# A change to a kernel

A Trainium2 kernel in raw Bass. Each change is traced through the code before it is run; then its result is given, and at the end why.

## The inputs

From the reference program:

~~~python
D_MODEL = 1024
BATCH = 1
SEQ = 256
DEPTH = 1
RWKV_WIDTH = D_MODEL // 2
RWKV_HEAD = 64
RWKV_HEADS = RWKV_WIDTH // RWKV_HEAD
DECAY_RANK = 64
AAA_RANK = 64
GATE_RANK = 128
RWKV_SPLITS = (RWKV_WIDTH, 2 * RWKV_WIDTH, 3 * RWKV_WIDTH,
               3 * RWKV_WIDTH + DECAY_RANK, 3 * RWKV_WIDTH + DECAY_RANK + AAA_RANK)
N_RWKV_COLS = 3 * RWKV_WIDTH + DECAY_RANK + AAA_RANK + GATE_RANK
LNX_EPS = 64e-5
S5_WIDTH = D_MODEL // 2
S5_GROUP = 16
S5_GROUPS = S5_WIDTH // S5_GROUP
S5_STATE = 64
STEP_MIN = 1e-3
STEP_MAX = 1e-1
N_IN_COLS = N_RWKV_COLS + S5_WIDTH + 2 * D_MODEL
D_FF = 256 * ((8 * D_MODEL // 3 + 255) // 256)
CONV_WIDTH = 3
NORM_EPS = 1e-6
DEPTH_2 = 2
CTX_LEN = 256
GRID_W = 64
GLA_HEADS = 4
GLA_KEY = D_MODEL // 2
GLA_VAL = D_MODEL
GLA_DK = GLA_KEY // GLA_HEADS
GLA_DV = GLA_VAL // GLA_HEADS
GLA_GATE_RANK = 16
GLA_TAU = 16.0
GLA_CHUNK = 64
MLA_HEADS = D_MODEL // 128
MLA_Q_RANK = 3 * D_MODEL // 8
MLA_KV_RANK = D_MODEL // 4
MLA_NOPE = 128
def setup_inputs(seed=0):
    out = dict(first_inputs(seed))
    for name, value in second_inputs(seed + 1).items():
        if name != "x":
            out[name + "_2"] = value
    return out
def setup_inputs(seed=0):
    import zlib
    import numpy as np
    out = dict(_drawn_inputs(seed))
    spreads = {}
    factors = {'b_gate': 8.0,
     'rwkv_w2': 8.0,
     'rwkv_lnx_b': 4.528,
     's5_a_re': 8.0,
     's5_b_glu': 8.0,
     'ffn_conv_b': 3.477,
     'ctx_2': 8.0,
     'c_ctx_2': 8.0,
     'b_ada_2': 6.305,
     'b_in_2': 8.0,
     'gla_wa_f_2': 8.0,
     'gla_ba_f_2': 44.443,
     'gla_wa_b_2': 8.0,
     'gla_ba_b_2': 33.67,
     'gla_norm_g_2': 8.0,
     'mla_q_norm_2': 8.0,
     'mla_kv_norm_2': 8.0,
     'mla_wuq_2': 8.0,
     'mla_wukv_2': 6.327,
     'mla_wo_2': 6.447,
     'conv_dw_2': 2.856,
     'conv_db_2': 8.0,
     'conv_ln_g_2': 35.404,
     'conv_ln_b_2': 64.0,
     'ffn_db_2': 8.0}
    for name, (base, spread) in spreads.items():
        noise = np.random.default_rng([zlib.crc32(name.encode()), seed]).standard_normal(out[name].shape)
        drawn = base * np.exp(spread * noise) if base else spread * noise
        out[name] = __import__('jax').numpy.asarray(drawn.astype(out[name].dtype))
    for name, factor in factors.items():
        out[name] = (out[name] * factor).astype(out[name].dtype)
    return out
~~~

## The kernel

This version passes the check below. Parts that the changes do not touch are left out, as marked.

~~~python
from contextlib import ExitStack
import numpy as np
import concourse.bass as bass
from concourse import mybir
P = 128
F32 = mybir.dt.float32
U32 = mybir.dt.uint32
ALU = mybir.AluOpType
ACT = mybir.ActivationFunctionType
AX_X = mybir.AxisListType.X
D = 1024
DT = D // P
TX = 256
EPS = 1e-6
RW = 512
RH = 64
RT = RW // P
# ... lines 18 to 23 stand in the diff
FF1 = 2816
FT = FF1 // P
LAYERS = 2
GH, GDK, GDV = 4, 128, 256
LEVELS = 7
MH = 8
MLA_SCALE = (128 + 64) ** -0.5
ALPHA = (2.0 * LAYERS) ** 0.25
CW = 31
CPAD = (CW - 1) // 2
IN0 = dict(q=0, k=512, v=1024, r=2048, f=3072, b=3088, cq=3104, ckv=3488, kr=3744, ca=3808, cg=4832, gate=5856)
# ... lines 35 to 40 left out
SLAB = 8
# ... lines 42 to 60 left out
def shape_tables():
# ... lines 62 to 92 left out
    part = np.zeros((P, P))
    part[[64 * e + s for e in range(2) for s in swapped(64)], np.arange(P)] = 1
    return one, np.concatenate(mats + masks + [rope, twice.astype(np.float32), part.astype(np.float32)], 1)
ONE_NAMES = ["ident", "blk64", "low16 up16", "lowoff id64", "up64 upd64", "strips"]
# ... lines 97 to 142 left out
class Steps:
    def __init__(self, sem, table):
        self.sem, self.table, self.n = sem, table, 0
    def step(self, name=None):
        self.n += 1
        if name is not None:
            self.table[name] = (self.sem, self.n)
        return 1
def build(nc, t_in, out, known):
    table, stream, slab_last, job_of = {}, [], {}, {}
    ctx = ExitStack()
    with ctx:
        total = 53200
        sb = ctx.enter_context(nc.sbuf_tensor("sb", [P, total], F32))
        ps = ctx.enter_context(nc.psum_tensor("ps", [P, BANKS, 512], F32))
        sem = lambda n: ctx.enter_context(nc.semaphore(n))
        vector_steps, scalar_steps, pool_steps = sem("vector_steps"), sem("scalar_steps"), sem("pool_steps")
# ... lines 160 to 166 left out
        def alloc(*shape):
            n = int(np.prod(shape))
            a = sb[:, top[0]:top[0] + n]
            top[0] += n
            assert top[0] <= total, top[0]
            if len(shape) == 2:
                a = a.rearrange("p (a b) -> p a b", b=shape[1])
            elif len(shape) == 3:
                a = a.rearrange("p (a b c) -> p a b c", b=shape[1], c=shape[2])
            return a
# ... lines 177 to 179 left out
        C = {n: one[:, i, :] for i, n in enumerate(ONE_NAMES)}
        C["ones"] = alloc(P)
        for n in ONE_NAMES[2:5]:
            C[n.split()[0]], C[n.split()[1]] = C[n][:, 0:64], C[n][:, 64:128]
# ... lines 184 to 189 stand in the diff
            c = PCOL[(key, i)] if (key, i) in PCOL else PCOL[key + (i,)]
            return par[:, c:c + n]
        pe = act = ve = po = None
        names = dict(loaded, V=vector_steps, A=scalar_steps, G=pool_steps, T=tensor_jobs)
        T, A, V, G = (Steps(x, table) for x in "TAVG")
        def step_of(step):
            if not known:
                return tensor_jobs, 1
            return names[known[step][0]], known[step][1]
        def at(step):
            return step_of(step)[1]
        block = ctx.enter_context(nc.Block())
        xT = X[:, :, 0:TX]
# ... lines 203 to 271 left out
        H = alloc(DT, 512)
# ... lines 273 to 289 left out
        S = alloc(2, GH, GDV)
# ... lines 291 to 326 left out
        acc = lambda m: conv_slot[m][:, 0:512]
        top[0] = b2_mark + FT * 512 + 8 * (TX + 2) + 4 * 512
        lnS = alloc(512)
        lnq = alloc(2, 512)
        gtc = alloc(DT, 512)
# ... lines 332 to 343 left out
        def open_job(key, hold=False):
            while jobs[0] % BANKS in held:
                jobs[0] += 1
            b = jobs[0] % BANKS
            jobs[0] += 1
            if hold:
                held.add(b)
            if b in bank_job:
                pe.wait_ge(*step_of(("free", bank_job[b])))
            bank_job[b] = key
            job_of[key] = b
            return ps[:, b, :]
        open_slabs = []
        def close_job(key):
            for s in open_slabs:
                slab_last[s] = ("job", key)
            open_slabs.clear()
            return T.step(("job", key))
        def slab_done(ins, last):
            if open_slabs and not last:
                s = open_slabs.pop()
                slab_last[s] = ("slab", s)
                ins.then_inc(tensor_jobs, T.step(("slab", s)))
        def tile(name, l, r0, c):
            i = len(stream)
            stream.append((name, l, r0, c))
            s = i // SLAB
            if i % SLAB == 0:
                pe.wait_ge(slab_loaded[s % RING], 16 * (s // RING + 1))
            if i % SLAB == SLAB - 1:
                open_slabs.append(s)
            return ring[:, s % RING, i % SLAB, :]
# ... lines 376 to 386 left out
        def project(key, name, l, ms, kt, rhs, n, ready=None):
            o = open_job(key)
            for i, c in enumerate(ms):
                for k in range(kt):
                    if ready is not None and i == 0:
                        pe.wait_ge(*step_of(ready(k)))
                    w = tile(name, l, k * P, c)
# ... lines 394 to 399 stand in the diff
            o = open_job(key)
            for k in range(kt):
                ins = pe.matmul(o[:, 0:n], C[stat], src(k), start=(k == 0), stop=(k == kt - 1))
            ins.then_inc(tensor_jobs, close_job(key))
        def a_norm(tag, src, ready=None):
            for k in range(DT):
                if ready is not None:
                    act.wait_ge(*step_of(ready(k)))
                act.activation(tmp8[:, k, :], src[:, k, :], ACT.Square).then_inc(scalar_steps, A.step((tag, "sq", k)))
            a_rstd(tag)
        def both_tables():
            act.add_instruction(mybir.InstLoadActFuncSet(name=nc.get_next_instruction_name(), engine=mybir.EngineType.Activation, act_func_set_id=LN_EXP_SET))
        def a_rstd(tag):
            both_tables()
            act.wait_ge(tensor_jobs, at(("job", (tag, "ms"))))
            act.activation(rstd[:, 0, 0:TX], bank((tag, "ms"))[:, 0:TX], ACT.Ln, bias=eps_col[:, 0:1], scale=1.0 / D).then_inc(scalar_steps, A.step(("free", (tag, "ms"))))
            act.wait_ge(scalar_steps, A.n)
            act.activation(rstd[:, 0, 0:TX], rstd[:, 0, 0:TX], ACT.Exp, scale=-0.5).then_inc(scalar_steps, A.step((tag, "rstd")))
        def t_warm():
            pe.wait_ge(vector_steps, at("ones"))
            for _ in range(WARM):
                pe.matmul(ps[:, BANKS - 1, 0:P], C["ones"], C["ones"], start=True, stop=True)
        def t_norm(tag):
            o = open_job((tag, "ms"))
            for k in range(DT):
                pe.wait_ge(scalar_steps, at((tag, "sq", k)))
                ins = pe.matmul(o[:, 0:TX], C["ones"], tmp8[:, k, :], start=(k == 0), stop=(k == DT - 1))
            ins.then_inc(tensor_jobs, close_job((tag, "ms")))
        def v_norm(tag, src, dst, gain, resid=None):
# ... lines 429 to 439 left out
        def t_proj1(which, js):
            for j in js:
                c = (NRW if which == "u" else 0) + 2 * j * P
                project((which, j), "w_in", 0, [c, c + P], DT, lambda k: h[:, k, :], TX,
                        ready=(lambda k: ("n1", "n", k)) if (which, j) == ("u", 0) else None)
# ... lines 445 to 450 left out
                act.wait_ge(tensor_jobs, at(("job", (which, j))))
                act.copy(dst, bank((which, j)).rearrange("p (a b) -> p a b", b=TX)).then_inc(scalar_steps, A.step(("free", (which, j))))
        def a_gate1(j):
            act.wait_ge(tensor_jobs, at(("job", ("g", j))))
            for e in range(2):
                act.activation(gates[:, 2 * j + e, :], bank(("g", j))[:, e * TX:(e + 1) * TX], ACT.Sigmoid,
                                      bias=pc("b_gate", 2 * j + e)).then_inc(scalar_steps, A.step(("free", ("g", j)) if e else None))
# ... lines 458 to 471 left out
                    act.wait_ge(tensor_jobs, at(("job", (n, j))))
# ... lines 473 to 476 left out
                act.wait_ge(tensor_jobs, at(("job", ("zg", j))))
# ... lines 478 to 489 left out
            act.wait_ge(tensor_jobs, at(("job", ("ss", 1))))
# ... lines 491 to 542 left out
                ve.wait_ge(tensor_jobs, at(("job", ("ss", j))))
# ... lines 544 to 572 left out
                ve.wait_ge(tensor_jobs, at(("job", ("bo", j))))
# ... lines 574 to 593 left out
                    act.wait_ge(tensor_jobs, at(("job", ("tr", n, tt))))
# ... lines 595 to 621 left out
                    ve.wait_ge(tensor_jobs, at(("job", ("gr", n, e))))
# ... lines 623 to 655 left out
            act.wait_ge(tensor_jobs, at(("job", ("ch", s, e))))
# ... lines 657 to 660 left out
            ve.wait_ge(tensor_jobs, at(("job", ("ch", s, e))))
# ... lines 662 to 664 left out
                ve.tensor_tensor(flat(mats(e, res)), flat(mats(e, res)), o, ALU.add).then_inc(vector_steps, V.step(("free", ("ch", s, e))))
# ... lines 666 to 699 left out
                act.wait_ge(tensor_jobs, at(("job", ("w", e))))
# ... lines 701 to 704 left out
                act.wait_ge(tensor_jobs, at(("job", ("tat", q))))
# ... lines 706 to 710 left out
                act.wait_ge(tensor_jobs, at(("job", ("u0", e))))
# ... lines 712 to 764 left out
                    ve.wait_ge(tensor_jobs, at(("job", ("us", c))))
# ... lines 766 to 768 left out
                    ve.wait_ge(tensor_jobs, at(("job", ("su", c))))
# ... lines 770 to 780 left out
                act.wait_ge(tensor_jobs, at(("job", ("y", c))))
# ... lines 782 to 786 left out
                act.wait_ge(tensor_jobs, at(("job", ("yv", j))))
# ... lines 788 to 804 left out
                ve.wait_ge(tensor_jobs, at(("job", ("ym", j))))
# ... lines 806 to 943 left out
                act.wait_ge(tensor_jobs, at(("job", ("bt", g))))
# ... lines 945 to 950 left out
            ve.wait_ge(tensor_jobs, at(("job", ("bu", s))))
# ... lines 952 to 954 left out
            ve.tensor_tensor(fwd2, bu, sin, ALU.mult).then_inc(vector_steps, V.step(("free", ("bu", s))))
# ... lines 956 to 964 left out
                ve.wait_ge(tensor_jobs, at(("job", ("ys", s // 4 - 1))))
# ... lines 966 to 979 left out
            ve.wait_ge(tensor_jobs, at(("job", ("ys", m))))
# ... lines 981 to 993 left out
                act.wait_ge(tensor_jobs, at(("job", ("gl", j))))
# ... lines 995 to 1003 left out
        def t_merge1():
# ... lines 1005 to 1009 left out
            for j in range(4):
                project(("wo", j), "w_out", 0, [2 * j * P, (2 * j + 1) * P], DT, lambda k: mixin[:, k, :], TX,
                        ready=(lambda k: ("mi", k // 2)) if j == 0 else None)
# ... lines 1013 to 1021 left out
                ins.then_inc(tensor_jobs, close_job((tag, "ms")))
# ... lines 1023 to 1025 left out
                ve.wait_ge(tensor_jobs, at(("job", ("bs", j))))
# ... lines 1027 to 1031 left out
                ve.wait_ge(tensor_jobs, at(("job", ("br", j))))
# ... lines 1033 to 1037 left out
            act.wait_ge(tensor_jobs, at(("job", (job, j))))
# ... lines 1039 to 1046 left out
        def t_ffn1():
            for m in range(FT):
                project(("up", m), "ffn_w_up", 0, [m * P, (FT + m) * P], DT, lambda k: h[:, k, :], TX,
                        ready=(lambda k: ("n3", "n", k)) if m == 0 else None)
# ... lines 1051 to 1055 left out
            for j in range(4):
                project(("dn", j), "ffn_w_down", 0, [2 * j * P, (2 * j + 1) * P], FT, lambda k: u1[:, k, :], TX,
                        ready=(lambda k: ("u1", k)) if j == 0 else None)
# ... lines 1059 to 1061 left out
        def a_ffn1():
            for m in range(FT):
                e = m % 2
                act.wait_ge(tensor_jobs, at(("job", ("up", m))))
# ... lines 1066 to 1072 left out
                for g in range(2):
                    act.activation(zb[e][:, g, :], o[:, g, :], ACT.Identity, bias=pc("conv_b", g * FT + m),
                                          scale=pc(("conv_w", 2), g * FT + m)).then_inc(scalar_steps, A.step(("free", ("up", m)) if g else None))
# ... lines 1076 to 1079 left out
            act.wait_ge(tensor_jobs, at(("job", ("n3", "ms"))))
# ... lines 1081 to 1108 left out
        def t_ada(l, j):
# ... lines 1110 to 1113 left out
            for k in range(DT):
                w = tile4("w_ada_2", l, k * P, j * 512)
                q = 32 * (k % 4)
                ins = pe.matmul(o[q:q + 32, :], cond[:, k, c0:c0 + 32], w, start=(j == 0 and k < 4), stop=(j == ADA - 1 and k >= 4),
                                skip_group_check=True)
            ins.then_inc(tensor_jobs, close_job(("ada_group", l, j)))
        ada_done = [0]
        def more_ada(n=1):
            for _ in range(n):
                t_ada(ada_done[0] // ADA, ada_done[0] % ADA)
                ada_done[0] += 1
# ... lines 1125 to 1133 left out
            act.wait_ge(tensor_jobs, at(("job", ("ada_group", l, ADA - 1))))
            act.copy(mrow, bank(("ada", l))).then_inc(scalar_steps, A.step(("free", ("ada", l))))
        def v_ada_tr(l):
            ve.wait_ge(tensor_jobs, at(("job", ("adt", l))))
# ... lines 1138 to 1143 left out
            for part in range(2):
                a0 = (3 * part + 1) * DT
                ve.tensor_scalar(mod[:, l, a0:a0 + DT, :], mod[:, l, a0:a0 + DT, :], 1.0, None, ALU.add).then_inc(vector_steps, V.step(("mod", l)))
        def a_mod(l, part, n, ready):
            act.wait_ge(vector_steps, at(("mod", l)))
            for k in range(DT):
                act.wait_ge(*step_of(ready(k)))
                for c in range(n // TX):
                    act.activation(H[:, k, c * TX:(c + 1) * TX], X[:, k, c * TX:(c + 1) * TX], ACT.Identity,
                                   bias=mod[:, l, 3 * part * DT + k, c:c + 1],
                                   scale=mod[:, l, (3 * part + 1) * DT + k, c:c + 1]).then_inc(scalar_steps, A.step(("H", l, part, k)))
# ... lines 1155 to 1163 stand in the diff
            t_gate2(l, "c")
            for hf in range(2):
                o = [open_job(("v", l, hf, tt)) for tt in range(4)]
                for k in range(DT):
                    w = tile4("w_in_2", l, k * P, IN0["v"] + hf * 512)
                    for tt in range(4):
                        ins = pe.matmul(o[tt], H[:, k, tt * P:(tt + 1) * P], w, start=(k == 0), stop=(k == DT - 1), skip_group_check=True)
                        if tt == 3:
                            slab_done(ins, k == DT - 1)
                        if k == DT - 1:
                            ins.then_inc(tensor_jobs, T.step(("job", ("v", l, hf, tt))) if tt < 3 else close_job(("v", l, hf, tt)))
        def a_gla_in(l, n):
            for m in range(4):
                act.wait_ge(tensor_jobs, at(("job", ("k", l, m))))
                if m == 0:
                    act.wait_ge(vector_steps, at(("b2_free", l)))
                act.activation(kT[:, m, :], bank(("k", l, m)), ACT.Identity, bias=pc(("b_in", l, "k"), m)).then_inc(scalar_steps, A.step(("free", ("k", l, m))))
            act.wait_ge(tensor_jobs, at(("job", ("lr", l))))
            act.activation(lr, bank(("lr", l)), ACT.Identity, bias=pc(("b_in", l, "lr"), 0)).then_inc(scalar_steps, A.step(("free", ("lr", l))))
            a_gate2(l, "c")
        def v_gla_in(l, n):
            for m in range(4):
                ve.wait_ge(tensor_jobs, at(("job", ("q", l, m))))
# ... lines 1187 to 1189 left out
            ve.wait_ge(*step_of("loaded_rowsl%d" % l))
            for hf in range(2):
                for tt in range(4):
                    ve.wait_ge(tensor_jobs, at(("job", ("v", l, hf, tt))))
# ... lines 1194 to 1222 left out
                act.wait_ge(tensor_jobs, at(("job", ("gz", l, ph, d, i))))
# ... lines 1224 to 1253 left out
                ins.then_inc(tensor_jobs, close_job(("D", l, u, "cs"[w])))
# ... lines 1255 to 1269 left out
                    ins.then_inc(tensor_jobs, close_job(("at", l, u, j)))
# ... lines 1271 to 1274 left out
                ins.then_inc(tensor_jobs, close_job(("at", l, u, "d")))
# ... lines 1276 to 1280 left out
                ins.then_inc(tensor_jobs, close_job(("kt", l, u)))
# ... lines 1282 to 1290 left out
                    ins.then_inc(tensor_jobs, close_job(("S", l, u, w)))
# ... lines 1292 to 1334 left out
            act.wait_ge(tensor_jobs, at(("job", ("D", l, u, "c"))))
# ... lines 1336 to 1343 left out
                act.wait_ge(tensor_jobs, at(("job", ("D", l, u, "s"))))
# ... lines 1345 to 1356 left out
                act.wait_ge(tensor_jobs, at(("job", ("kt", l, u))))
# ... lines 1358 to 1393 left out
                    ve.wait_ge(tensor_jobs, at(("job", ("kt", l, u - 1))))
# ... lines 1395 to 1411 left out
                    po.wait_ge(tensor_jobs, at(("job", ("at", l, u - 1, 3))))
# ... lines 1413 to 1425 left out
                    ve.wait_ge(tensor_jobs, at(("job", ("at", l, u, lev // 2))))
# ... lines 1427 to 1433 left out
                ve.wait_ge(tensor_jobs, at(("job", ("at", l, u, "d"))))
# ... lines 1435 to 1441 left out
                    ve.wait_ge(tensor_jobs, at(("job", ("O", l, u, w))))
# ... lines 1443 to 1445 left out
                        ve.tensor_copy(dst, src).then_inc(vector_steps, V.step(("free", ("O", l, u, w))))
                    else:
                        ve.tensor_tensor(dst, dst, src, ALU.add).then_inc(vector_steps, V.step(("free", ("O", l, u, w))))
# ... lines 1449 to 1452 left out
                    ve.wait_ge(tensor_jobs, at(("job", ("S", l, u, w))))
# ... lines 1454 to 1490 left out
                act.wait_ge(tensor_jobs, at(("job", ("on", l, hd))))
# ... lines 1492 to 1497 left out
            act.wait_ge(tensor_jobs, at(("job", ("r", l, m))))
# ... lines 1499 to 1525 left out
            act.wait_ge(tensor_jobs, at(("job", ("gt", l, b, m))))
# ... lines 1527 to 1537 left out
                ve.wait_ge(tensor_jobs, at(("job", ("br2", l, b, m))))
# ... lines 1539 to 1572 left out
                act.wait_ge(tensor_jobs, at(("job", ("cq", l, m))))
                act.activation(cq[:, m, 0:n], bank(("cq", l, m))[:, 0:n], ACT.Identity, bias=pc(("b_in", l, "cq"), m)).then_inc(scalar_steps, A.step(("free", ("cq", l, m))))
            for m in range(2):
                act.wait_ge(tensor_jobs, at(("job", ("ckv", l, m))))
                act.activation(ckv[:, m, :], bank(("ckv", l, m)), ACT.Identity, bias=pc(("b_in", l, "ckv"), m)).then_inc(scalar_steps, A.step(("free", ("ckv", l, m))))
            act.wait_ge(tensor_jobs, at(("job", ("kr", l))))
# ... lines 1579 to 1583 left out
            act.wait_ge(tensor_jobs, at(("job", ("cqn", l))))
# ... lines 1585 to 1590 left out
            act.wait_ge(tensor_jobs, at(("job", ("ckvn", l))))
# ... lines 1592 to 1597 left out
        def rope(x, turned, key, name=None):
            cos, sin = two[:, TWO_ROPE:TWO_ROPE + TX], two[:, TWO_ROPE + TX:TWO_ROPE + 2 * TX]
            ve.wait_ge(tensor_jobs, at(("job", key)))
            ve.tensor_tensor(turned, bank(key)[:, 0:TX], sin, ALU.mult).then_inc(vector_steps, V.step(("free", key)))
# ... lines 1602 to 1648 left out
                act.wait_ge(tensor_jobs, at(("job", ("sc", l, hd - 2, n // P - 1))))
            act.wait_ge(tensor_jobs, at(("job", ("qn", l, hd))))
# ... lines 1651 to 1828 left out
        def v_taps(l, n, a, b):
            for t in range(a, b):
                m, j = t // CW * 2, t % CW
                ve.wait_ge(vector_steps, V.n)
                for e in range(2):
                    o_ = acc(m + e)[:, 0:n].rearrange("p (a b) -> p a b", b=TX)
                    s_ = hc(m + e)[:, 0:n // TX, j:j + TX]
                    if j == 0:
                        ve.tensor_scalar(o_, s_, pc(("conv_dw", l, j), m + e), pc(("conv_db", l), m + e), ALU.mult, ALU.add).then_inc(vector_steps, V.step())
# ... lines 1838 to 1840 left out
        def t_branch_c(l, n):
            for m in range(DT):
                if m == 1:
                    if l == 0:
                        more_ada()
                    t_ln_mean(("cl", l), n)
                if m == 4:
                    t_ln_var(("cl", l), n)
                project(("gt", l, 2, m), "w_in_2", l, [IN0["gate"] + 2 * D + m * P], DT, hr(n), n)
            for m in range(DT):
                project(("br2", l, 2, m), "conv_wo_2", l, [m * P], DT, lambda k: acc(k)[:, 0:n], n,
                        ready=(lambda k: ("csilu", l, k)) if m == 0 else None)
        def a_branch_c(l, n):
            for m in range(DT):
                if m == 2:
# ... lines 1856 to 1868 stand in the diff
            ins = pe.matmul(o[:, 0:n], C["ones"], lnS[:, 0:n], start=True, stop=True)
            ins.then_inc(tensor_jobs, close_job((tag, "mean")))
        def v_ln_sum(tag, buf, n, k):
            ve.wait_ge(vector_steps, V.n)
            if k == 1:
                ve.tensor_tensor(lnS[:, 0:n], buf(0)[:, 0:n], buf(1)[:, 0:n], ALU.add).then_inc(vector_steps, V.step((tag, "sum")))
# ... lines 1875 to 1912 stand in the diff
            ve.tensor_scalar(buf(k)[:, 0:n], buf(k)[:, 0:n], pc(gain, k), pc(beta, k), ALU.mult, ALU.add).then_inc(vector_steps, V.step((tag, "out", k)))
        def Xk(k):
            return X[:, k, :]
        def t_wout(l, n):
# ... lines 1917 to 1943 stand in the diff
                    t_ada_tr(1)
# ... lines 1945 to 1950 stand in the diff
                e = m % 2
                act.wait_ge(vector_steps, at(("z2pads", l)))
                if m >= 2:
                    act.wait_ge(vector_steps, at(("u2", l, m - 2)))
                for g in range(2):
                    key = ("fu", l, m) if n == TX else ("fu", l, m, g)
                    act.wait_ge(tensor_jobs, at(("job", key)))
                    o = bank(key)[:, g * TX:(g + 1) * TX] if n == TX else bank(key)
                    o = o.rearrange("p (a b) -> p a b", b=TX)
                    act.copy(z2[e][:, g, 0:c, 1:TX + 1], o).then_inc(scalar_steps, A.step())
                    act.activation(zb2[e][:, g, 0:n].rearrange("p (a b) -> p a b", b=TX), o, ACT.Identity,
                                          bias=pc(("ffn_db", l), g * FT + m), scale=pc(("ffn_dw", l, 1), g * FT + m)).then_inc(scalar_steps, A.step(("free", key)))
                table[("z2", l, m)] = table[("free", key)]
# ... lines 1964 to 1968 left out
        def a_silu2(l, n, m):
            act.wait_ge(vector_steps, at(("cz", l, m)))
            act.activation(zb2[m % 2][:, 0, 0:n], zb2[m % 2][:, 0, 0:n], ACT.Silu).then_inc(scalar_steps, A.step(("si", l, m)))
# ... lines 1972 to 2001 left out
        def _(tensor):
# ... lines 2003 to 2036 left out
            more_ada()
            t_merge1()
            more_ada()
            t_norm("n3")
            t_ffn1()
            for l in range(LAYERS):
                n = 512 if l == 0 else TX
                t_gla_in(l, n)
                t_gla(l)
                t_gla_out(l, n)
                t_branch(l, n, 0, "gla_wo_2", lambda k: O[:, k, 0:n], ahead=2, ready=lambda k: ("yo", l, k))
                t_mla(l, n)
# ... lines 2049 to 2061 stand in the diff
        def _(scalar):
            nonlocal act
            act = scalar
            act.wait_ge(vector_steps, at("consts"))
            a_norm("n1", xT, ready=lambda k: "loaded_x%d" % (k // 4))
# ... lines 2067 to 2085 left out
            a_merge1()
            a_norm("n3", xT, ready=lambda k: ("n2", "res", k))
            a_ffn1()
            for l in range(LAYERS):
                n = 512 if l == 0 else TX
# ... lines 2091 to 2098 stand in the diff
                a_branch(l, n, 0, gt)
# ... lines 2100 to 2111 stand in the diff
            ve = vector
            ve.memset(C["ones"], 1.0).then_inc(vector_steps, V.step("ones"))
            ve.memset(eps_col[:, 0:1], EPS).then_inc(vector_steps, V.step())
            ve.memset(eps_col[:, 1:2], LNX_EPS).then_inc(vector_steps, V.step())
            ve.memset(eps_col[:, 2:3], 1.0).then_inc(vector_steps, V.step("consts"))
# ... lines 2117 to 2149 left out
            table[("b2_free", 0)] = table[("n4", "res", DT - 1)]
            for l in range(LAYERS):
# ... lines 2152 to 2154 left out
                v_gla_out(l, n)
                v_branch(l, n, 0, gt, None)
                v_mla(l, n)
                v_branch(l, n, 1, gtm, gtmp)
                for k in range(DT):
# ... lines 2160 to 2170 stand in the diff
            nonlocal po
            po = gpsimd
            po.wait_ge(loaded["par"], at("loaded_par"))
            po.dma_start(flat(cond), t_in["cond"]).then_inc(loaded["cond"], 16)
            po.dma_start(flat_of(s5b), t_in["s5b"]).then_inc(loaded["s5"], 16)
# ... lines 2176 to 2179 left out
            po.dma_start(X[:, :, TX:512], t_in["ctx"]).then_inc(loaded["ctx"], 16)
            po.wait_ge(vector_steps, at(("b2_free", 0)))
            for l in range(LAYERS):
# ... lines 2183 to 2191 left out
        def _(sp):
# ... lines 2193 to 2202 left out
            sp.wait_ge(vector_steps, at((("l2", LAYERS - 1), "out", DT - 1)))
            sp.dma_start(out, X[:, :, 0:TX]).then_inc(out_stored, 16)
# ... lines 2205 to 2267 left out
def make(new, known, n_slabs):
    nc = new()
    shapes = dict(_SHAPES, w=(n_slabs, P, SLAB, P))
    t_in = {n: nc.dram_tensor(f"in_{n}", s, F32, kind="ExternalInput").ap() for n, s in shapes.items()}
    out = nc.dram_tensor("out_xt", (P, DT, TX), F32, kind="ExternalOutput").ap()
    stream, table = build(nc, t_in, out, known)
    return nc, stream, table
def kernel(**inputs):
# ... lines 2276 to 2278 left out
    _, stream, table = make(new, {}, 1024)
    nc, stream, _ = make(new, table, len(stream) // SLAB)
# ... lines 2281 to 2284 left out
~~~

## The check

Each version is built for the chip and then run in the instruction-level simulator with its race detector on. The run must end, and the outputs must be finite and agree with the reference within bounds. A version can fail by a data race, a semaphore race, a deadlock, NaN or inf, wrong values, a read of memory that it has not written, or a refusal by the build. The simulator fills memory that was never written with NaN and refuses most reads of bytes that still belong to an earlier tile.

## Change 1, to the kernel above

~~~diff
--- before.py
+++ after.py
@@ -18,6 +18,7 @@
 NRW = 3 * RW + 64 + 64 + 128
 NRT = NRW // P
 LNX_EPS = 64e-5
+PIVOT = 4
 LN_EXP_SET = 6
 LOG_DECAY = float(np.exp(-0.5))
 S5_TILES = 16
@@ -184,6 +185,7 @@
         mod = alloc(LAYERS, 48, 2)
         X = alloc(DT, 512)
         eps_col = alloc(4)
+        coef = alloc(LAYERS * 2, 2 * DT, 2)
         cond = alloc(DT, CONDW)
         base_top = top[0]
         def pc(key, i=0, n=1):
@@ -394,6 +396,17 @@
                     ins = pe.matmul(o[:, i * n:(i + 1) * n], w, rhs(k), start=(k == 0), stop=(k == kt - 1))
                     slab_done(ins, i == len(ms) - 1 and k == kt - 1)
             ins.then_inc(tensor_jobs, close_job(key))
+        def project_across(jobs_, name, l, kt, rhs, n, ready):
+            o = [open_job(key) for key, _ in jobs_]
+            for k in range(kt):
+                pe.wait_ge(*step_of(ready(k)))
+                for j, (key, ms) in enumerate(jobs_):
+                    for i, c in enumerate(ms):
+                        w = tile(name, l, k * P, c)
+                        ins = pe.matmul(o[j][:, i * n:(i + 1) * n], w, rhs(k), start=(k == 0 and i == 0), stop=(k == kt - 1), skip_group_check=True)
+                        slab_done(ins, k == kt - 1)
+                    if k == kt - 1:
+                        ins.then_inc(tensor_jobs, T.step(("job", key)) if j < len(jobs_) - 1 else close_job(key))
         def bank(key):
             return ps[:, job_of[key], :]
         def ones_sum(key, src, kt, n, stat="ones"):
@@ -1155,9 +1168,9 @@
         def hr(n):
             return lambda k: H[:, k, 0:n]
         def t_gla_in(l, n):
-            for m in range(4):
-                project(("k", l, m), "w_in_2", l, [IN0["k"] + m * P], DT, hr(512), 512,
-                        ready=(lambda k: ("H", l, 0, k)) if m == 0 else None)
+            project_across([(("k", l, m), [IN0["k"] + m * P]) for m in range(2)], "w_in_2", l, DT, hr(512), 512, lambda k: ("H", l, 0, k))
+            for m in range(2, 4):
+                project(("k", l, m), "w_in_2", l, [IN0["k"] + m * P], DT, hr(512), 512)
             project(("lr", l), "w_in_2", l, ["lr"], DT, hr(512), 512)
             for m in range(4):
                 project(("q", l, m), "w_in_2", l, [IN0["q"] + m * P], DT, hr(n), n)
@@ -1856,13 +1869,14 @@
                     a_ln_sq(("cl", l), acc, n)
                 if m == 4:
                     a_ln_rs(("cl", l), n)
+                if m == DT - 1:
+                    for k in range(DT):
+                        act.wait_ge(vector_steps, at((("cl", l), "nrm", k)))
+                        act.activation(acc(k)[:, 0:n], acc(k)[:, 0:n], ACT.Silu, bias=pc(("conv_ln_b", l), k),
+                                              scale=pc(("conv_ln_g", l), k)).then_inc(scalar_steps, A.step(("csilu", l, k)))
                 act.wait_ge(tensor_jobs, at(("job", ("gt", l, 2, m))))
                 act.activation(gtc[:, m, 0:n], bank(("gt", l, 2, m))[:, 0:n], ACT.Sigmoid,
                                       bias=pc(("b_in", l, "gate"), 2 * DT + m)).then_inc(scalar_steps, A.step(("free", ("gt", l, 2, m))))
-            for k in range(DT):
-                act.wait_ge(vector_steps, at((("cl", l), "nrm", k)))
-                act.activation(acc(k)[:, 0:n], acc(k)[:, 0:n], ACT.Silu, bias=pc(("conv_ln_b", l), k),
-                                      scale=pc(("conv_ln_g", l), k)).then_inc(scalar_steps, A.step(("csilu", l, k)))
         def t_ln_mean(tag, n):
             pe.wait_ge(vector_steps, at((tag, "sum")))
             o = open_job((tag, "mean"))
@@ -1875,38 +1889,145 @@
             elif k > 1:
                 ve.tensor_tensor(lnS[:, 0:n], lnS[:, 0:n], buf(k)[:, 0:n], ALU.add).then_inc(vector_steps, V.step((tag, "sum")))
         def t_ln_var(tag, n):
+            pe.wait_ge(vector_steps, at((tag, "sqsum")))
             o = open_job((tag, "var"))
-            for k in range(DT):
-                pe.wait_ge(scalar_steps, at((tag, "sq", k)))
-                ins = pe.matmul(o[:, 0:n], C["ones"], lnq[:, k % 2, 0:n], start=(k == 0), stop=(k == DT - 1))
-                ins.then_inc(tensor_jobs, T.step((tag, "sqread", k)) if k < DT - 1 else close_job((tag, "var")))
+            pe.matmul(o[:, 0:n], C["ones"], lnS[:, 0:n], start=True, stop=True).then_inc(tensor_jobs, close_job((tag, "var")))
         def a_ln_sq(tag, buf, n):
             for k in range(DT):
                 act.wait_ge(vector_steps, at((tag, "cen", k)))
-                if k >= 2:
-                    act.wait_ge(tensor_jobs, at((tag, "sqread", k - 2)))
-                act.activation(lnq[:, k % 2, 0:n], buf(k)[:, 0:n], ACT.Square).then_inc(scalar_steps, A.step((tag, "sq", k)))
+                if k >= 3:
+                    act.wait_ge(vector_steps, at((tag, "sqread", k - 2)))
+                act.activation((lnq[:, k % 2] if k else lnS)[:, 0:n], buf(k)[:, 0:n], ACT.Square).then_inc(scalar_steps, A.step((tag, "sq", k)))
+        def v_ln_sqsum(tag, n, k):
+            ve.wait_ge(scalar_steps, at((tag, "sq", k)))
+            ve.wait_ge(vector_steps, V.n)
+            ve.tensor_tensor(lnS[:, 0:n], lnS[:, 0:n], lnq[:, k % 2, 0:n], ALU.add).then_inc(vector_steps, V.step((tag, "sqread", k)))
+            table[(tag, "sqsum")] = table[(tag, "sqread", k)]
         def a_ln_rs(tag, n):
             both_tables()
             act.wait_ge(tensor_jobs, at(("job", (tag, "var"))))
             act.activation(lnS[:, 0:n], bank((tag, "var"))[:, 0:n], ACT.Ln, bias=eps_col[:, 0:1], scale=1.0 / D).then_inc(scalar_steps, A.step(("free", (tag, "var"))))
             act.wait_ge(scalar_steps, A.n)
             act.activation(lnS[:, 0:n], lnS[:, 0:n], ACT.Exp, scale=-0.5).then_inc(scalar_steps, A.step((tag, "rs")))
-        def v_ln(tag, buf, n, gain=None, beta=None):
+        def v_ln(tag, buf, n):
             ve.wait_ge(vector_steps, V.n)
             ve.wait_ge(tensor_jobs, at(("job", (tag, "mean"))))
             for k in range(DT):
                 ve.scalar_tensor_tensor(out=buf(k)[:, 0:n], in0=bank((tag, "mean"))[:, 0:n], scalar=-1.0 / D, in1=buf(k)[:, 0:n],
                                                 op0=ALU.mult, op1=ALU.add).then_inc(vector_steps, V.step((tag, "cen", k)))
+                if k >= 3:
+                    v_ln_sqsum(tag, n, k - 2)
             table[("free", (tag, "mean"))] = table[(tag, "cen", DT - 1)]
+            for k in (DT - 2, DT - 1):
+                v_ln_sqsum(tag, n, k)
             ve.wait_ge(scalar_steps, at((tag, "rs")))
-            ve.wait_ge(vector_steps, V.n)
             for k in range(DT):
                 ve.tensor_tensor(buf(k)[:, 0:n], buf(k)[:, 0:n], lnS[:, 0:n], ALU.mult).then_inc(vector_steps, V.step((tag, "nrm", k)))
-                if gain is not None and k:
-                    v_affine(tag, buf, n, gain, beta, k - 1)
-            if gain is not None:
-                v_affine(tag, buf, n, gain, beta, DT - 1)
+            ve.wait_ge(vector_steps, V.n)
+        def t_ln_pivot(tag, n):
+            pe.wait_ge(vector_steps, at((tag, "sum")))
+            o = open_job((tag, "pivot"))
+            pe.matmul(o[:, 0:n], C["ones"], lnS[:, 0:n], start=True, stop=True).then_inc(tensor_jobs, close_job((tag, "pivot")))
+        def t_ln_close(tag, n, fill=None):
+            pe.wait_ge(vector_steps, at((tag, "rest")))
+            o = open_job((tag, "delta"))
+            pe.matmul(o[:, 0:n], C["ones"], lnS[:, 0:n], start=True, stop=False, skip_group_check=True)
+            pe.wait_ge(vector_steps, at((tag, "sqsum")))
+            ov = open_job((tag, "var"))
+            pe.matmul(ov[:, 0:n], C["ones"], lnq[:, 0, 0:n], start=True, stop=False, skip_group_check=True)
+            if fill is not None:
+                fill()
+            pe.wait_ge(vector_steps, at((tag, "cen", DT - 1)))
+            pe.matmul(o[:, 0:n], C["ones"], X[:, DT - 1, 0:n], start=False, stop=True, skip_group_check=True).then_inc(
+                tensor_jobs, T.step(("job", (tag, "delta"))))
+            pe.wait_ge(scalar_steps, at((tag, "sq", DT - 1)))
+            pe.matmul(ov[:, 0:n], C["ones"], gtc[:, DT - 1, 0:n], start=False, stop=True, skip_group_check=True).then_inc(
+                tensor_jobs, close_job((tag, "var")))
+        def a_ln_close(tag, n, nxt):
+            for k in range(DT):
+                act.wait_ge(vector_steps, at((tag, "cen", k)))
+                act.activation(gtc[:, k, 0:n], X[:, k, 0:n], ACT.Square).then_inc(scalar_steps, A.step((tag, "sq", k)))
+            both_tables()
+            act.wait_ge(tensor_jobs, at(("job", (tag, "delta"))))
+            act.activation(lnq[:, 1, 0:n], bank((tag, "delta"))[:, 0:n], ACT.Square, scale=1.0 / D).then_inc(scalar_steps, A.step((tag, "delta2")))
+            act.wait_ge(vector_steps, at((tag, "var")))
+            act.activation(lnS[:, 0:n], lnq[:, 1, 0:n], ACT.Ln, bias=eps_col[:, 0:1]).then_inc(scalar_steps, A.step())
+            act.wait_ge(scalar_steps, A.n)
+            act.activation(lnS[:, 0:n], lnS[:, 0:n], ACT.Exp, scale=-0.5).then_inc(scalar_steps, A.step((tag, "rs")))
+            if nxt is None:
+                return
+            a = coef[:, 2 * nxt[0] + nxt[1]]
+            for k in range(DT):
+                act.wait_ge(vector_steps, at((tag, "nrm", k)))
+                for c in range(n // TX):
+                    cols = slice(c * TX, (c + 1) * TX)
+                    act.activation(H[:, k, cols], X[:, k, cols], ACT.Identity, bias=a[:, DT + k, c:c + 1],
+                                   scale=a[:, k, c:c + 1]).then_inc(scalar_steps, A.step(("H", *nxt, k)))
+        def v_coef(l, part, gain, beta):
+            a = coef[:, 2 * l + part]
+            up = mod[:, l, (3 * part + 1) * DT:(3 * part + 2) * DT, :]
+            by = lambda key: pc(key, 0, DT).unsqueeze(2).to_broadcast([P, DT, 2])
+            ve.tensor_tensor(a[:, 0:DT, :], up, by(gain), ALU.mult).then_inc(vector_steps, V.step())
+            ve.tensor_tensor(a[:, DT:2 * DT, :], up, by(beta), ALU.mult).then_inc(vector_steps, V.step())
+            ve.wait_ge(vector_steps, V.n)
+            ve.tensor_tensor(a[:, DT:2 * DT, :], a[:, DT:2 * DT, :], mod[:, l, 3 * part * DT:(3 * part + 1) * DT, :], ALU.add).then_inc(vector_steps, V.step(("coef", l, part)))
+        def v_ln_close(l, n, jobname, gate, tag, gain, beta, nxt):
+            if nxt is not None:
+                v_coef(*nxt, gain, beta)
+            for m in range(DT):
+                ve.tensor_scalar(X[:, m, 0:n], X[:, m, 0:n], ALPHA, None, ALU.mult).then_inc(vector_steps, V.step())
+            ve.wait_ge(vector_steps, V.n)
+            def off_pivot(k):
+                ve.scalar_tensor_tensor(out=X[:, k, 0:n], in0=bank((tag, "pivot"))[:, 0:n], scalar=-1.0 / (PIVOT * P), in1=X[:, k, 0:n],
+                                                op0=ALU.mult, op1=ALU.add).then_inc(vector_steps, V.step((tag, "cen", k)))
+                table[("free", (tag, "pivot"))] = table[(tag, "cen", k)]
+            def off_mean(k):
+                ve.scalar_tensor_tensor(out=X[:, k, 0:n], in0=bank((tag, "delta"))[:, 0:n], scalar=-1.0 / D, in1=X[:, k, 0:n],
+                                                op0=ALU.mult, op1=ALU.add).then_inc(vector_steps, V.step((tag, "off", k)))
+                table[("free", (tag, "delta"))] = table[(tag, "off", k)]
+            for m in range(DT - 2):
+                v_resid(l, n, jobname, gate, m)
+                if m < PIVOT:
+                    v_ln_sum(tag, Xk, n, m)
+            ve.wait_ge(tensor_jobs, at(("job", (tag, "pivot"))))
+            ve.wait_ge(vector_steps, V.n)
+            for k in range(DT - 2):
+                off_pivot(k)
+            ve.wait_ge(vector_steps, V.n)
+            ve.tensor_tensor(lnS[:, 0:n], X[:, 4, 0:n], X[:, 5, 0:n], ALU.add).then_inc(vector_steps, V.step())
+            v_resid(l, n, jobname, gate, DT - 2)
+            ve.wait_ge(vector_steps, V.n)
+            off_pivot(DT - 2)
+            ve.wait_ge(vector_steps, V.n)
+            ve.tensor_tensor(lnS[:, 0:n], lnS[:, 0:n], X[:, DT - 2, 0:n], ALU.add).then_inc(vector_steps, V.step((tag, "rest")))
+            for k in range(1, DT - 1):
+                ve.wait_ge(scalar_steps, at((tag, "sq", k)))
+                ve.wait_ge(vector_steps, V.n)
+                ve.tensor_tensor(lnq[:, 0, 0:n], gtc[:, 0, 0:n] if k == 1 else lnq[:, 0, 0:n], gtc[:, k, 0:n], ALU.add).then_inc(vector_steps, V.step((tag, "sqsum")))
+            v_resid(l, n, jobname, gate, DT - 1)
+            ve.wait_ge(vector_steps, V.n)
+            off_pivot(DT - 1)
+            ve.wait_ge(tensor_jobs, at(("job", (tag, "delta"))))
+            ve.wait_ge(scalar_steps, at((tag, "delta2")))
+            off_mean(0)
+            ve.wait_ge(tensor_jobs, at(("job", (tag, "var"))))
+            ve.scalar_tensor_tensor(out=lnq[:, 1, 0:n], in0=bank((tag, "var"))[:, 0:n], scalar=1.0 / D, in1=lnq[:, 1, 0:n],
+                                            op0=ALU.mult, op1=ALU.subtract).then_inc(vector_steps, V.step((tag, "var")))
+            table[("free", (tag, "var"))] = table[(tag, "var")]
+            off_mean(1)
+            off_mean(2)
+            ve.wait_ge(scalar_steps, at((tag, "rs")))
+            for k in range(DT):
+                ve.wait_ge(vector_steps, at((tag, "off", k)))
+                ve.tensor_tensor(X[:, k, 0:n], X[:, k, 0:n], lnS[:, 0:n], ALU.mult).then_inc(vector_steps, V.step((tag, "nrm", k)))
+                if k + 3 < DT:
+                    off_mean(k + 3)
+                if nxt is None and k:
+                    v_affine(tag, Xk, n, gain, beta, k - 1)
+            for k in range(DT - 1 if nxt is None else 0, DT):
+                if nxt is not None:
+                    ve.wait_ge(scalar_steps, at(("H", *nxt, k)))
+                v_affine(tag, Xk, n, gain, beta, k)
             ve.wait_ge(vector_steps, V.n)
         def v_affine(tag, buf, n, gain, beta, k):
             ve.wait_ge(vector_steps, at((tag, "nrm", k)))
@@ -1917,27 +2038,25 @@
             for m in range(DT):
                 project(("wo2", l, m), "w_out_2", l, [m * P], DT, lambda k: Y[:, k, 0:n], n,
                         ready=(lambda k: ("Y", l, 2, k)) if m == 0 else None)
-        def v_resid(l, n, jobname, gate, tag):
-            for m in range(DT):
-                ve.tensor_scalar(X[:, m, 0:n], X[:, m, 0:n], ALPHA, None, ALU.mult).then_inc(vector_steps, V.step())
-            ve.wait_ge(vector_steps, V.n)
-            for m in range(DT):
-                ve.wait_ge(tensor_jobs, at(("job", (jobname, l, m))))
-                for c in range(n // TX):
-                    ve.scalar_tensor_tensor(out=X[:, m, c * TX:(c + 1) * TX], in0=bank((jobname, l, m))[:, c * TX:(c + 1) * TX],
-                                                    scalar=mod[:, l, gate * DT + m, c:c + 1], in1=X[:, m, c * TX:(c + 1) * TX],
-                                                    op0=ALU.mult, op1=ALU.add).then_inc(vector_steps, V.step(("free", (jobname, l, m)) if c == n // TX - 1 else None))
-                v_ln_sum(tag, Xk, n, m)
+                if m == PIVOT + 1:
+                    t_ln_pivot(("l1", l), n)
+        def v_resid(l, n, jobname, gate, m):
+            ve.wait_ge(tensor_jobs, at(("job", (jobname, l, m))))
+            for c in range(n // TX):
+                ve.scalar_tensor_tensor(out=X[:, m, c * TX:(c + 1) * TX], in0=bank((jobname, l, m))[:, c * TX:(c + 1) * TX],
+                                                scalar=mod[:, l, gate * DT + m, c:c + 1], in1=X[:, m, c * TX:(c + 1) * TX],
+                                                op0=ALU.mult, op1=ALU.add).then_inc(vector_steps, V.step(("free", (jobname, l, m)) if c == n // TX - 1 else None))
         def t_ffn2(l, n):
             H_ready = lambda k: ("H", l, 1, k)
             for m in range(FT):
-                if n == TX:
-                    project(("fu", l, m), "ffn_wup_2", l, [m * P, (FT + m) * P], DT, hr(n), n,
-                            ready=H_ready if m == 0 else None)
+                if m == 0:
+                    project_across([(("fu", l, m), [m * P, (FT + m) * P])] if n == TX else [(("fu", l, m, g), [(g * FT + m) * P]) for g in range(2)],
+                                   "ffn_wup_2", l, DT, hr(n), n, H_ready)
+                elif n == TX:
+                    project(("fu", l, m), "ffn_wup_2", l, [m * P, (FT + m) * P], DT, hr(n), n)
                 else:
                     for g in range(2):
-                        project(("fu", l, m, g), "ffn_wup_2", l, [(g * FT + m) * P], DT, hr(n), n,
-                                ready=H_ready if (m, g) == (0, 0) else None)
+                        project(("fu", l, m, g), "ffn_wup_2", l, [(g * FT + m) * P], DT, hr(n), n)
                 if l == 0 and m % 2 and ada_done[0] < 2 * ADA:
                     more_ada()
                 if l == 0 and m == ADA_OUT + 1:
@@ -1945,6 +2064,8 @@
             for m in range(DT):
                 project(("fd", l, m), "ffn_wdown_2", l, [m * P], FT, lambda k: u2[:, k, 0:n], n,
                         ready=(lambda k: ("u2", l, k)) if m == 0 else None)
+                if m == PIVOT + 1:
+                    t_ln_pivot(("l2", l), n)
         def a_ffn2(l, n):
             c = n // TX
             for m in range(FT):
@@ -2049,13 +2170,9 @@
                 t_branch(l, n, 1, "mla_wo_2", lambda k: mO[:, k, 0:n], ahead=GATES_AHEAD)
                 t_branch_c(l, n)
                 t_wout(l, n)
-                t_ln_mean(("l1", l), n)
-                t_ln_var(("l1", l), n)
-                if l == 0:
-                    more_ada()
+                t_ln_close(("l1", l), n, more_ada if l == 0 else None)
                 t_ffn2(l, n)
-                t_ln_mean(("l2", l), n)
-                t_ln_var(("l2", l), n)
+                t_ln_close(("l2", l), n)
             while len(stream) % SLAB:
                 stream.append(None)
         @block.scalar
@@ -2091,8 +2208,6 @@
                 if l == 0:
                     act.wait_ge(loaded["ctx"], at("loaded_ctx"))
                     a_mod(l, 0, 512, lambda k: ("n4", "res", k))
-                else:
-                    a_mod(l, 0, 512, lambda k: (("l2", l - 1), "out", k))
                 a_gla_in(l, n)
                 a_gla(l)
                 a_gla_out(l, n)
@@ -2100,12 +2215,9 @@
                 a_mla(l, n)
                 a_branch(l, n, 1, gtm, first=2)
                 a_branch_c(l, n)
-                a_ln_sq(("l1", l), Xk, n)
-                a_ln_rs(("l1", l), n)
-                a_mod(l, 1, n, lambda k: (("l1", l), "out", k))
+                a_ln_close(("l1", l), n, (l, 1))
                 a_ffn2(l, n)
-                a_ln_sq(("l2", l), Xk, n)
-                a_ln_rs(("l2", l), n)
+                a_ln_close(("l2", l), n, (l + 1, 0) if l + 1 < LAYERS else None)
         @block.vector
         def _(vector):
             nonlocal ve
@@ -2160,11 +2272,9 @@
                     v_ln_sum(("cl", l), acc, n, k)
                 v_ln(("cl", l), acc, n)
                 v_branch(l, n, 2, gtc, gct)
-                v_resid(l, n, "wo2", 2, ("l1", l))
-                v_ln(("l1", l), Xk, n, ("ln1_g", l), ("ln1_b", l))
+                v_ln_close(l, n, "wo2", 2, ("l1", l), ("ln1_g", l), ("ln1_b", l), (l, 1))
                 v_ffn2(l, n)
-                v_resid(l, n, "fd", 5, ("l2", l))
-                v_ln(("l2", l), Xk, n, ("ln2_g", l), ("ln2_b", l))
+                v_ln_close(l, n, "fd", 5, ("l2", l), ("ln2_g", l), ("ln2_b", l), (l + 1, 0) if l + 1 < LAYERS else None)
                 table[("b2_free", l + 1)] = table[(("l2", l), "out", DT - 1)]
         @block.gpsimd
         def _(gpsimd):
~~~

### Trace

1. Hunks in order.
 - Constant `PIVOT = 4`.
 - `coef` adds 4·16·2 = 128 fp32 (512 B) per partition below `base_top`.
 - `project_across` opens several banks and loops k outermost.
 - `t_gla_in`: k jobs 0 and 1 go across.
 - `a_branch_c`: the Silu loop moves ahead of gate m=7.
 - The "cl" norm sums squares on Vector into `lnS` through `lnq`.
 - New `t_ln_pivot`, `t_ln_close`, `a_ln_close`, `v_coef`, `v_ln_close` use X, `lnS`, `lnq`, `gtc`, `coef`, H and banks pivot, delta, var.
 - `v_resid` becomes per tile; `t_wout` and the down projection issue the pivot sum after m=5; `t_ffn2` m=0 goes across.
 - The callers drop `a_mod` for l=1 and for part 1.

2. Space. 512 B more against `total = 53200` (212800 B). The sum of allocations stands largely in left-out lines, so it cannot be formed; `assert top[0] <= total` would stop the build. Left open, small.

3. `project_across`, PSUM bits. With n=256, one job and `ms` of two, k=0,i=0 has start and clears the whole bank's bits; k=0,i=1 has no start and writes columns 256..511. Does it add to stale data? The Trainium skill's PSUM page says a matmul without `first_mm` overwrites where the bit is clear, and i=0 set bits only on columns 0..255. Then k=1..7 accumulate in both halves. With n=512 each job has its own bank and `start` at k=0. Correct.

4. Its counts. At k<7, `slab_done(ins, False)` pops a finished slab and increments. At k=7 nothing is popped; job j=0 takes `T.step(("job", key))`, the last takes `close_job`, which assigns all open slabs to itself. Each `T.step` is taken in PE program order and matmuls complete in that order, so the values match. The total number of tiles per pair is still 16, so any alignment needed by `tile4` later in the stream is unchanged. The stream order is recorded by the same calls.

5. "cl" norm. `cen` 0 allows sq0 into `lnS`; is PE still reading the sum there? Vector waited for job mean before cen0, so that is closed. At k=3 Vector issues cen3 and then sqsum(1): it waits for sq1 (hence sq0) and adds `lnq[1]`. sq2 writes `lnq[0]`; sq3 waits for sqread 1 before it rewrites `lnq[1]`. At k=7 comes sqsum(5), then 6 and 7. sq7 waits for sqread 5, issued right after cen7: no cycle. `sqsum` names sqread 7, and PE waits for it. Each sqsum's `V.n` wait covers the cen results before nrm, replacing the removed wait. nrm waits for rs, after the squares read `acc`. Closed.

6. Silu moved. At m=7 Act waits for nrm, which needs rs (Act, m=4) and var (PE, before gate 4). Gates 4..6 are drained by Act before that point. PE reaches gate 7, then `br2`, which waits for csilu; Act waits for no `br2` job. No cycle.

7. `v_ln_close`, first half. ALPHA on X, wait, resid 0..5, with `lnS` = X0+X1, +X2, +X3; `(tag,"sum")` ends at k=3. PE issues wo2 0..5, then pivot waits for that sum: Vector needs only jobs 0..3 for it. Vector then waits for pivot and subtracts pivot/512 from tiles 0..5. PE goes on with wo2 6 and 7 in other banks, so no bank is shared while read. `lnS = X4+X5` comes after the pivot job, so PE has read the old `lnS`. Tile 6 follows with a wait at each dependency; "rest" is then tiles 4+5+6.

8. Squares. Act squares X[k] into `gtc[:,k]` after cen k. Is `gtc` still read by `v_branch`? That is earlier on Vector, and cen k follows it. Does `gtc` lie under u2 in the second norm? `top[0] = b2_mark + FT * 512 + 8 * (TX + 2) + 4 * 512` places `lnS`, `lnq`, `gtc` past FT·512 and past z2 (2·2·2·258 = 8·258) and zb2 (4·512), as the printed indexing needs. Vector sums k=1..6 into `lnq[:,0]`, starting from `gtc[0]+gtc[1]`; sq1 implies sq0. Last name of "sqsum" is k=6.

9. Deadlock in the close. PE waits for rest, starts delta; waits for sqsum, starts var; runs the ada group; waits for cen7. Vector needs for cen7 only job 7, issued before the close, and sq1..6, which need cen1..6 already issued. Then delta closes, sq7 (Act, after cen7) closes var. The pivot bank is freed at cen7; any job wanting it waits on a step that comes without that job. `fill` comes before delta's end, but its bank waits need at most cen7. No cycle.

10. Delta and var. Tiles 0..3 sum to zero after the pivot, so delta is the sum over tiles 4..7 = 1024·(mean − pivot). Act squares delta/1024 into `lnq[1]`; Vector waits for delta2 before reading the same bank, so Act and Vector do not collide there. Vector computes var/1024 − delta²; the op order `mult, subtract` gives in0·s − in1. PSUM is one input, SBUF the other: legal. Squares are finished before off_mean(0), as delta2 is later than sq7 on Act.

11. `lnS` again: Ln writes it after job delta (PE read done) and after Vector's "var". Ln itself reads `lnq[1]`. Then Exp after a wait, and nrm waits for rs. nrm k waits for off k; off_mean(0..2) precede, and k+3 supplies 3..7. Free of delta is off 7. Good.

12. H and `coef`. `a[k] = (1+s)·g`, `a[8+k] = (1+s)·b + shift`, after a `V.n` wait; that equals the old affine followed by `a_mod`. Act reads `coef` after nrm, later on Vector. `pc(key, 0, DT)` needs eight adjacent columns in `par`; the layout is left out. For (1,0), mod[1] must already be written by Vector; `t_ada_tr(1)` sits inside `t_ffn2`, but the line calling `v_ada_tr(1)` is left out, and no printed line contradicts it.

13. WAR on H and X. H writes follow nrm, which follows all wo2 or fd jobs, hence all earlier PE reads of H. For l=0 the second norm has n=512, filling all H columns that `hr(512)` reads in layer 1. `v_affine` waits for `("H", *nxt, k)` before overwriting X[k]. With `nxt` None, affine k−1 trails nrm k, and 7 comes last; the store waits for out 7.

14. Next layer early start. k projections now begin before out 7; they write only PSUM. Act's write of kT still waits for `b2_free`, equal to out 7, and Vector does not need kT for that. Banks for k0 and k1 held fd jobs whose frees come before nrm. No cycle.

15. Weighing. No fault is found in printed lines. Open are space, the `par` column order and the place of `v_ada_tr(1)`. The riskiest new access is Act's squares into `gtc` and X being overwritten by off_mean; `ve.wait_ge(scalar_steps, at((tag, "delta2")))` closes the latter. The forecast is a pass.

Verdict before the run: it passes the check (chance of passing: 82 in 100).

### Result

The version passed the check. It also gave the right result on a Trainium2 chip.

## Why change 1 passed

A near version failed with a data race:

~~~text
PsumBankConflict: PSUM bank conflict (core 0): Activation READ(ps) and the earlier DVE READ(ps) both use PSUM bank 4, partitions 0-31, and nothing orders them: the earlier instruction is DVE instruction #1376 and engine Activation is only synchronized with DVE instructions through #1375.
[cut]
~~~

From that version to this one:

~~~diff
--- before.py
+++ after.py
@@ -2009,7 +2009,7 @@
             off_pivot(DT - 1)
             ve.wait_ge(tensor_jobs, at(("job", (tag, "delta"))))
+            ve.wait_ge(scalar_steps, at((tag, "delta2")))
             off_mean(0)
             ve.wait_ge(tensor_jobs, at(("job", (tag, "var"))))
-            ve.wait_ge(scalar_steps, at((tag, "delta2")))
             ve.scalar_tensor_tensor(out=lnq[:, 1, 0:n], in0=bank((tag, "var"))[:, 0:n], scalar=1.0 / D, in1=lnq[:, 1, 0:n],
                                             op0=ALU.mult, op1=ALU.subtract).then_inc(vector_steps, V.step((tag, "var")))
~~~

The place that the near version left unprotected is the delta bank. It has two readers on different engines: Activation squares it, `act.activation(lnq[:, 1, 0:n], bank((tag, "delta"))[:, 0:n], ACT.Square, scale=1.0 / D)`, and Vector reads it in `off_mean`. Both wait for PE's job `(tag, "delta")`, and that job alone leaves them unordered against each other. In this version `ve.wait_ge(scalar_steps, at((tag, "delta2")))` stands before `off_mean(0)`, so Vector's first read follows the square's completion.

The near version had the same wait after `off_mean(0)`, where it protected `lnq[:, 1, 0:n]` and the later `off_mean` reads, but not that first read. Its run reports two reads, Activation against DVE, in bank 4, with Activation synchronised with DVE only through #1375. Likely #1376 is `off_mean(0)` and #1375 is `off_pivot(DT - 1)`, whose `(tag, "cen", DT - 1)` Activation awaits before its last tile square; the message names no lines.

The rule comes from the message and the Trainium skill's PSUM page: two engines may not use one bank and quadrant at once, reads against reads included.

The wait makes no cycle: the square needs only `cen` steps and the delta job, none of which depends on `off_mean`. The version also gave the right result on a chip.

The trace in hindsight. The forecast was right. Step 10 decided it: "Vector waits for delta2 before reading the same bank, so Act and Vector do not collide there" is the protection that the near version lacks. Recounted: `coef` 4·16·2 = 128 fp32, 512 B; `sq7` waits for sqread 5; `off_mean` 0..2, then 3..7.

The result settles the doubts left open in steps 2, 12 and 15: space, the adjacent `par` columns and the place of `v_ada_tr(1)`. Step 14's "Banks for k0 and k1 held fd jobs" rested on an unprinted `BANKS` and on held banks. Step 15 credits the delta2 line with guarding X only; step 10 had already named the bank.

To carry over. When a change gives one PSUM bank a second reader on another engine, check that a completion wait between the two readers stands before the later one's first read; waiting for the producing matmul does not order the readers.
